# A change to a kernel

A Trainium2 kernel in Tile for eight cores. Each change is traced through the code before it is run; then its result is given, and at the end why.

## The inputs

From the reference program:

~~~python
D_MODEL = 1024
BATCH = 1
SEQ = 512
DEPTH = 1
GLA_HEADS = 4
GLA_DK = 64
GLA_DV = 128
GLA_LOWRANK = 16
GLA_TAU = 16.0
GLA_CHUNK = 64
MOBA_HEADS = 8
MOBA_DH = 64
MOBA_BLOCK = 256
MOBA_TOPK = 3
MOBA_QCHUNK = 128
REL_BUCKETS = 32
REL_MAX_DIST = 128
MEM_LEN = 256
MEM_HEADS = 4
MEM_DH = 128
N_GROUPS = 4
EXPERTS_PER_GROUP = 8
N_EXPERTS = N_GROUPS * EXPERTS_PER_GROUP
TOPK_IN_GROUP = 2
D_EXPERT = 512
MOE_BLOCK = 128
EPS = 1e-6
GLA_QK = GLA_HEADS * GLA_DK
GLA_V = GLA_HEADS * GLA_DV
MOBA_W = MOBA_HEADS * MOBA_DH
MEM_W = MEM_HEADS * MEM_DH
IN_SPLITS = (GLA_QK, GLA_QK, GLA_V, GLA_V, GLA_LOWRANK, MOBA_W, MOBA_W, MOBA_W, D_MODEL, D_MODEL)
D_IN = sum(IN_SPLITS)
SPLIT_POINTS = tuple(sum(IN_SPLITS[:i + 1]) for i in range(len(IN_SPLITS) - 1))
kernel_name = 'hybrid_gla_moba_hmoe_block'
_drawn_inputs = setup_float32
def setup_float32(seed: int = 0) -> dict:
    key = jax.random.key(0)
    ks = jax.random.split(key, 26)
    f32 = jnp.float32
    L = DEPTH
    def nrm(k, shape, scale):
        return jax.random.normal(k, shape, f32) * scale
    def gain(k, shape):
        return 1.0 + 0.02 * jax.random.normal(k, shape, f32)
    return {
        'x': nrm(ks[0], (BATCH, SEQ, D_MODEL), 1.0),
        'mem': nrm(ks[1], (BATCH, MEM_LEN, D_MODEL), 1.0),
        'g_mem': gain(ks[2], (D_MODEL,)),
        'rel_bias': nrm(ks[3], (REL_BUCKETS, MOBA_HEADS), 0.5),
        'g_mix': gain(ks[4], (L, D_MODEL)),
        'w_in': nrm(ks[5], (L, D_MODEL, D_IN), D_MODEL ** -0.5),
        'w_alpha_up': nrm(ks[6], (L, GLA_LOWRANK, GLA_QK), GLA_LOWRANK ** -0.5),
        'b_alpha': nrm(ks[7], (L, GLA_QK), 0.1),
        'g_gla_head': gain(ks[8], (L, GLA_HEADS, GLA_DV)),
        'w_proj_gla': nrm(ks[9], (L, GLA_V, D_MODEL), GLA_V ** -0.5),
        'w_proj_moba': nrm(ks[10], (L, MOBA_W, D_MODEL), MOBA_W ** -0.5),
        'w_out': nrm(ks[11], (L, D_MODEL, D_MODEL), D_MODEL ** -0.5),
        'g_cross': gain(ks[12], (L, D_MODEL)),
        'w_cq': nrm(ks[13], (L, D_MODEL, MEM_W), D_MODEL ** -0.5),
        'w_ckv': nrm(ks[14], (L, D_MODEL, 2 * MEM_W), D_MODEL ** -0.5),
        'w_co': nrm(ks[15], (L, MEM_W, D_MODEL), MEM_W ** -0.5),
        'g_moe': gain(ks[16], (L, D_MODEL)),
        'w_router_group': nrm(ks[17], (L, D_MODEL, N_GROUPS), D_MODEL ** -0.5),
        'b_router_group': nrm(ks[18], (L, N_GROUPS), 0.01),
        'w_router_expert': nrm(ks[19], (L, D_MODEL, N_EXPERTS), D_MODEL ** -0.5),
        'b_router_expert': nrm(ks[20], (L, N_EXPERTS), 0.01),
        'w_exp_gate': nrm(ks[21], (L, N_EXPERTS, D_MODEL, D_EXPERT), D_MODEL ** -0.5),
        'w_exp_up': nrm(ks[22], (L, N_EXPERTS, D_MODEL, D_EXPERT), D_MODEL ** -0.5),
        'w_exp_down': nrm(ks[23], (L, N_EXPERTS, D_EXPERT, D_MODEL), D_EXPERT ** -0.5),
        'g_final': gain(ks[24], (D_MODEL,)),
    }
def setup_float32(seed=0):
    import zlib
    import numpy as np
    out = dict(_drawn_inputs(seed))
    spreads = {}
    factors = {'g_mem': 6.391,
     'g_gla_head': 3.826,
     'g_cross': 8.0,
     'b_router_group': 22.688,
     'b_router_expert': 26.8,
     'g_final': 8.145,
     'g_moe': 8.0}
    for name, (base, spread) in spreads.items():
        noise = np.random.default_rng([zlib.crc32(name.encode()), seed]).standard_normal(out[name].shape)
        drawn = base * np.exp(spread * noise) if base else spread * noise
        out[name] = __import__('jax').numpy.asarray(drawn.astype(out[name].dtype))
    for name, factor in factors.items():
        out[name] = (out[name] * factor).astype(out[name].dtype)
    return out
def setup_inputs():
    return {k: jnp.asarray(v).astype(jnp.bfloat16) for k, v in setup_float32(0).items()}
~~~

## The kernel

This version passes the check below. Parts that the changes do not touch are left out, as marked.

~~~python
import contextlib
import math
import ml_dtypes
import numpy as np
import concourse.bass as bass
import concourse.tile as tile
from concourse import mybir
BF = mybir.dt.bfloat16
F32 = mybir.dt.float32
F32R = mybir.dt.float32r
I32 = mybir.dt.int32
U16 = mybir.dt.uint16
AF = mybir.ActivationFunctionType
ALU = mybir.AluOpType
AX = mybir.AxisListType
ds = bass.ds
EPS = 1e-6
GROUPS = [list(range(8))]
W8 = ("core_a", "core_b", "hbm")
W4 = ("core_a", "core_b")
NPRE = (2, 2)
BIG = 1e30
def input_shard_spec():
    return {
        "b_alpha": (None, W4),
        "w_alpha_up": (None, None, W4),
        "g_gla_head": (None, W4, "hbm"),
        "rel_bias": (None, W8),
        "w_ckv": (None, None, W8),
        "w_exp_gate": (None, W8, None, None),
        "w_exp_up": (None, W8, None, None),
        "w_exp_down": (None, W8, None, None),
    }
def _consts():
    c = np.zeros((128, 704), np.float32)
    k = np.arange(128)
    c[:, 0:128] = np.eye(128)
    c[:, 128:256] = (k[:, None] < k[None, :])
    same = (k[:, None] // 64) == (k[None, :] // 64)
    c[:, 256:384] = same & (k[:, None] <= k[None, :])
    c[:, 384:448] = np.arange(1, 65)[None, :]
    for b in range(4):
        c[k, 448 + 64 * b + 16 * b + k % 16] = 1.0
    return c.astype(ml_dtypes.bfloat16)
def _bucket_onehot():
    j = np.arange(640)
    d = 511 - j
    n = np.maximum(d, 0)
    nf = np.maximum(n, 1).astype(np.float32)
    large = 16 + (np.log(nf / np.float32(16)) / np.float32(math.log(8.0)) * np.float32(16)).astype(np.int32)
    large = np.minimum(large, 31)
    b = np.where(n < 16, n, large)
    e = np.zeros((33, 640), np.float32)
    ok = d >= 0
    e[b[ok], j[ok]] = 1.0
    e[32, ~ok] = 1.0
    return e.astype(ml_dtypes.bfloat16)
def kernel(tc, ins, outs, dbg=None):
    nc = tc.nc
    with contextlib.ExitStack() as ctx:
        ctx.enter_context(tc.manual_schedule(engines={mybir.EngineType.PE, mybir.EngineType.Activation, mybir.EngineType.DVE}))
        _body(ctx, tc, nc, ins, outs[0], dbg)
def _body(ctx, tc, nc, ins, out, dbg):
    V, A, G, P, S = nc.vector, nc.scalar, nc.gpsimd, nc.tensor, nc.sync
    pers = ctx.enter_context(tc.sbuf_pool(name="pers", bufs=1))
    ps = ctx.enter_context(tc.psum_pool(name="ps", bufs=8))
    def T(pool, shape, dt, name, tag=None):
        return pool.tile(shape, dt, name=name, tag=tag or name)
    def PS(shape, dt=F32, tag="b"):
        return ps.tile(shape, dt, name=tag, tag=tag, bufs=7 if tag == "b" else 1)
    def dump(name, ap):
        if dbg is not None and name in dbg:
            nc.sync.dma_start(dbg[name][:], ap)
    def after(inst, prev):
        tc.add_manual_dep(inst.ins, prev.ins.name, mybir.DependencyInfo(mybir.DependencyClass.NoSync, mybir.DependencyReason.DATA),
                          reason="activation table order")
    A.preload_act_table_set("natural_log_exp_and_others")
    pid = nc.partition_id()
    h2 = pid // 2
    cdram = nc.inline_tensor(_consts(), name="cst_in")
    edram = nc.inline_tensor(_bucket_onehot(), name="oneh_in")
    exa = ctx.enter_context(tc.sbuf_pool(name="exa", bufs=1))
    mid_cm = tc.sbuf_pool(name="mid", bufs=1, side="right")
    mid = mid_cm.__enter__()
    early_cm = tc.sbuf_pool(name="early", bufs=1)
    early = early_cm.__enter__()
    xs = T(early, [128, 4, 1024], BF, "xs", "xs")
    xd = ins["x"][0, :, :].rearrange("(i p) d -> p i d", p=128)
    for i in range(4):
        S.dma_start(xs[:, i, :], xd[:, i, :])
    gm8 = T(early, [8, 128], BF, "gm8")
    A.dma_start(gm8[:], ins["g_mix"][0, :].rearrange("(k p) -> k p", p=128))
    cb = T(pers, [128, 704], BF, "cb")
    A.dma_start(cb[:], cdram[:])
    rb = T(early, [33, 1], BF, "rb")
    V.memset(rb[32:33, :], -BIG)
    A.dma_start(rb[0:32, :], ins["rel_bias"][:])
    oneh = T(early, [33, 640], BF, "oneh")
    A.dma_start(oneh[:], edram[:])
    rows = T(early, [48, 128], BF, "rows")
    V.memset(rows[:], 0.0)
    wau_b = T(early, [80, 64], BF, "wau_b")
    G.dma_start(wau_b[64:80, :], ins["w_alpha_up"][0, :, :])
    G.dma_start(rows[40:41, 0:64], ins["b_alpha"][:])
    G.dma_start(rows[41:42, 0:64], ins["g_gla_head"][0, :, :])
    G.dma_start(rows[32:40, :], ins["g_mem"][:].rearrange("(k p) -> k p", p=128))
    for n, nm in enumerate(["g_cross", "g_moe"]):
        G.dma_start(rows[8 * n + 8:8 * n + 16, :], ins[nm][0, :].rearrange("(k p) -> k p", p=128))
    win = ins["w_in"][0, :, :].rearrange("(k p) c -> p k c", p=128)
    def wload(dst, off, n):
        S.dma_start(dst, win[:, :, ds(off, n)] if not isinstance(off, int) else win[:, :, off:off + n])
    wA = T(early, [128, 8, 128], BF, "wA")
    wB = T(early, [128, 8, 128], BF, "wB")
# ... lines 114 to 122 left out
    mems = T(early, [128, 2, 1024], BF, "mems")
    S.dma_start(mems[:], ins["mem"][0, :, :].rearrange("(i p) d -> p i d", p=128))
    wload(wV[:, :, 0:64], pid * 64 + 512, 64)
    wload(wV[:, :, 64:128], (h2 * 4 + 1 - pid) * 64 + 512, 64)
    wload(wV[:, :, 128:192], pid * 64 + 2576, 64)
    wck = T(early, [128, 8, 128], BF, "wck")
    xo = T(pers, [64, 1024], BF, "xo")
    wp = T(mid, [128, 8, 1024], BF, "wp")
    wo = T(mid, [128, 8, 1024], BF, "wo")
    wod = ins["w_out"][0, :, :].rearrange("(k p) n -> p k n", p=128)
    wcq = T(mid, [128, 8, 512], BF, "wcq")
    wco = T(mid, [128, 4, 1024], BF, "wco")
    wr = T(pers, [128, 8, 36], BF, "wr")
    brow = T(pers, [64, 36], BF, "brow")
    G.dma_start(brow[:, 0:4], ins["b_router_group"][:].to_broadcast([64, 4]))
    G.dma_start(brow[:, 4:36], ins["b_router_expert"][:].to_broadcast([64, 32]))
    gfr = T(pers, [128, 512], BF, "gfr")
    for n in range(2):
        G.dma_start(gfr[n * 64:n * 64 + 64, :], ins["g_final"][n * 512:(n + 1) * 512].unsqueeze(0).to_broadcast([64, 512]))
    wge = [T(exa, [128, 8, 512], BF, f"wge{e}") for e in range(NPRE[0])]
    wue = [T(exa, [128, 8, 512], BF, f"wue{e}") for e in range(NPRE[1])]
    wde = []
    def eload(e, which):
        t, nm = {"g": (wge, "w_exp_gate"), "u": (wue, "w_exp_up"), "d": (wde, "w_exp_down")}[which]
        S.dma_start(t[e][:], ins[nm][0, e, :, :].rearrange("(k p) n -> p k n", p=128))
    skb = T(early, [128, 640], F32, "skb", "O")
    skd = nc.dram_tensor("skew_scratch", [128, 640], F32)
    bfull = T(early, [128, 512], F32, "bfull", "bfull")
    def late_loads():
        S.dma_start(skd[:], skb[:])
        wload(wDE[:], pid * 256 + 3088, 256)
        S.dma_start(wck[:], ins["w_ckv"][0, :, :].rearrange("(k p) c -> p k c", p=128))
        S.dma_start(xo[:], ins["x"][0, ds(pid * 64, 64), :])
        S.dma_start(bfull[:], bass.AP(skd[:].tensor, 127, [[639, 128], [1, 512]]))
        for m, nm in enumerate(("w_proj_gla", "w_proj_moba")):
            for b in range(4):
                S.dma_start(wp[:, 4 * m + b, :], ins[nm][0, :, :].rearrange("(r b a) n -> b r a n", r=8, b=4)[b])
        for q in range(2):
            S.dma_start(wo[:, 4 * q:4 * q + 4, :], wod[:, 4 * q:4 * q + 4, :])
        S.dma_start(wcq[:], ins["w_cq"][0, :, :].rearrange("(k p) n -> p k n", p=128))
        S.dma_start(wco[:], ins["w_co"][0, :, :].rearrange("(k p) n -> p k n", p=128))
        S.dma_start(wr[:, :, 0:4], ins["w_router_group"][0, :, :].rearrange("(k p) n -> p k n", p=128))
        S.dma_start(wr[:, :, 4:36], ins["w_router_expert"][0, :, :].rearrange("(k p) n -> p k n", p=128))
        for e in range(2):
            if e < NPRE[0]:
                eload(e, "g")
            if e < NPRE[1]:
                eload(e, "u")
    onesb = T(pers, [128, 128], BF, "onesb")
    V.memset(onesb[:], 1.0)
    onesf = T(pers, [128, 128], F32, "onesf")
    V.memset(onesf[:], 1.0)
    onesr = T(pers, [128, 128], F32R, "onesr")
    V.tensor_copy(onesr[:], onesf[:])
    epst = T(pers, [128, 1], F32, "epst")
    V.memset(epst[:], EPS)
    idb = cb[:, 0:128]
    ub = cb[:, 128:256]
    idft = T(pers, [128, 128], F32, "idft")
    idf = idft[:]
    mskf = T(early, [128, 128], F32, "mskf")
    G.tensor_copy(mskf[:], cb[:, 256:384])
    sind = cb[:, 448:704].rearrange("p (b m) -> p b m", b=4)
    pairm = T(pers, [128, 128], F32, "pairm")
    for a in range(2):
        for b in range(2):
            G.tensor_copy(pairm[64 * a:64 * a + 64, 64 * b:64 * b + 64], cb[64 * a:64 * a + 64, 64 * a:64 * a + 64])
    wz = T(early, [128, 512], BF, "wz", "ssb")
    V.memset(wz[:], 0.0)
    def warm(n, wsrc=cb):
        pw = PS([128, 512])
        for i in range(n):
            P.matmul(pw[:], onesb[:], wsrc[:, 0:512], start=True, stop=True)
    def rstd_of(dst, src, n):
        parts = dst.shape[0]
        A.activation(dst, src, AF.Ln, bias=epst[0:parts, :], scale=1.0 / n)
        return A.activation(dst, dst, AF.Exp, scale=-0.5)
    warm(6, wz)
    vec = T(pers, [128, 48], F32, "vec")
    ss = T(early, [128, 6], F32, "ss")
    rs = T(early, [128, 6], F32, "rs")
    junk = T(early, [128, 1024], BF, "junk")
    junk2 = T(early, [128, 1024], BF, "junk2", "ks")
    def sumsq_a(col, src):
        A.activation(junk[:], src, AF.Square, accum_out=ss[:, col:col + 1])
    pv = PS([128, 8], BF)
    P.transpose(pv[:], gm8[:], idb[0:8, 0:8])
    sumsq_a(0, xs[:, 0, :])
    A.copy(vec[:, 0:8], pv[:])
    V.scalar_tensor_tensor(junk2[:], xs[:, 1, :], 1.0, xs[:, 1, :], op0=ALU.mult, op1=ALU.mult, accum_out=ss[:, 1:2])
    sumsq_a(2, xs[:, 2, :])
    V.tensor_copy(idft[:], idb)
    rbb = T(early, [33, 128], BF, "rbb")
    V.tensor_copy(rbb[:], rb[:].to_broadcast([33, 128]))
    xh = T(early, [128, 8, 512], BF, "xh")
    xl = T(early, [128, 8, 512], BF, "xl")
    pts = [PS([128, 2, 512], BF) for _ in range(4)]
    for i in range(4):
        for k in range(8):
            P.transpose(pts[k // 2][:, k % 2, i * 128:(i + 1) * 128], xs[:, i, k * 128:(k + 1) * 128], idb)
    pbk = [PS([128, 320]) for _ in range(2)]
    for n in range(2):
        P.matmul(pbk[n][:], rbb[:], oneh[:, n * 320:(n + 1) * 320], start=True, stop=True)
    KO = (0, 2, 4, 6, 1, 3, 5, 7)
    for k in KO:
        pt = pts[k // 2][:, k % 2, :]
        A.activation(xh[:, k, :], pt, AF.Copy, scale=vec[:, k:k + 1])
        V.scalar_tensor_tensor(xl[:, k, :], pt, vec[:, k:k + 1], xh[:, k, :], op0=ALU.mult, op1=ALU.subtract)
        if k == 4:
            A.copy(skb[:, 0:320], pbk[0][:])
            V.tensor_copy(skb[:, 320:640], pbk[1][:])
    late_loads()
    sumsq_a(3, xs[:, 3, :])
    rstd_of(rs[:, 0:4], ss[:, 0:4], 1024)
    def mmk(pp, w, m, k, n):
        P.matmul(pp[0:m, :], w[:, k, :], (xh, xl)[n][:, k, :], start=(k == 0 and n == 0), stop=(k == 7 and n == 1))
    pC = PS([128, 512], tag="q")
    pA = PS([128, 512])
# ... lines 241 to 243 left out
    def go(n, pp, w, m, seq):
        for _ in range(n):
            if seq:
                k, t = seq.pop(0)
                P.matmul(pp[0:m, :], w[:, k, :], (xh, xl)[t][:, k, :], start=(k == 0 and t == 0), stop=(k == 7 and t == 1))
    for j in range(9):
        go(2, pC, wC, 80, seqC)
        if j > 0:
            go(2, pA, wA, 128, seqA)
        if j == 6:
            prb = PS([128, 512])
            for i in range(4):
                P.matmul(prb[:, i * 128:(i + 1) * 128], rs[:, i:i + 1].to_broadcast([128, 128]), idf, start=True, stop=True)
            A.copy(rbc[:], prb[:])
            pv = PS([128, 48], BF)
# ... lines 259 to 278 left out
    A.activation(lab[:], pal[:], AF.Abs, bias=ba)
    A.activation(lab[:], lab[:], AF.Exp, scale=-1.0)
    A.activation(lab[:], lab[:], AF.Ln, bias=1.0)
    sr = T(early, [64, 512], F32, "sr")
    A.activation(sr[:], ra[0:64, :], AF.Exp, scale=-1.0)
    A.activation(sr[:], sr[:], AF.Ln, bias=1.0)
    A.activation(sr[:], sr[:], AF.Exp, scale=-1.0)
    G.tensor_tensor(sr[:], sr[:], ra[0:64, :], op=ALU.mult)
    la = T(early, [64, 512], F32, "la")
# ... lines 288 to 298 left out
    def vproj(i):
        pvv = PS([128, 192])
        for k in range(8):
            for n, xx in enumerate((xh, xl)):
                P.matmul(pvv[:], xx[:, k, i * 128:(i + 1) * 128], wV[:, k, :], start=(k == 0 and n == 0),
                         stop=(k == 7 and n == 1))
        A.activation(vg[:, i, :], pvv[:, 0:128], AF.Copy, scale=rs[:, i:i + 1])
        A.activation(vm[:, i, 0:64], pvv[:, 128:192], AF.Copy, scale=rs[:, i:i + 1])
    PT = T(early, [128, 4, 512], F32, "PT", "xs")
    ssb_ = T(early, [128, 4, 512], F32, "ssb", "ssb")
    ssb = [ssb_[:, i, :] for i in range(4)]
    nmx = T(early, [128, 4], F32, "nmx")
    def score(i):
        n = (i + 1) * 128
        pss = PS([128, 512])
        P.matmul(pss[:, 0:n], qs[64:128, i * 128:(i + 1) * 128], ks[64:128, 0:n], start=True, stop=True)
        V.tensor_tensor(ssb[i][:, 0:n], pss[:, 0:n], bfull[:, 512 - n:512], op=ALU.add)
        V.tensor_reduce(nmx[:, i:i + 1], ssb[i][:, 0:n], axis=AX.X, op=ALU.max, negate=True)
        A.activation(ssb[i][:, 0:n], ssb[i][:, 0:n], AF.Exp, bias=nmx[:, i:i + 1])
    def ptrans(i):
        ppt = PS([128, 4, 128])
        for j in range(i + 1):
            P.transpose(ppt[:, j, :], ssb[i][:, j * 128:(j + 1) * 128], idf)
        dst = PT[:, 0:i + 1, i * 128:(i + 1) * 128]
        if i % 2 == 0:
            A.copy(dst, ppt[:, 0:i + 1, :])
        else:
            V.tensor_copy(dst, ppt[:, 0:i + 1, :])
    t1 = T(early, [64, 8, 64], F32, "t1")
# ... lines 328 to 333 left out
    vproj(0)
    V.tensor_tensor(t1[:], bb[:], bb[:, :, 31:32].to_broadcast([64, 8, 64]), op=ALU.subtract)
    score(3)
    A.activation(e1[:], fl(t1), AF.Exp, scale=1.0 / 16)
    A.activation(e2[:], fl(t1), AF.Exp, scale=-1.0 / 16)
    V.tensor_tensor(t2[:], bb[:], bb[:, :, 63:64].to_broadcast([64, 8, 64]), op=ALU.subtract)
    vproj(1)
    V.tensor_tensor(e1[:], e1[:], qs[0:64, :], op=ALU.mult)
    V.tensor_tensor(e2[:], e2[:], ks[0:64, :], op=ALU.mult)
    A.activation(e4[:], fl(t2), AF.Exp, scale=-1.0 / 16)
    score(2)
    G.tensor_tensor(e4[:], e4[:], ks[0:64, :], op=ALU.mult)
    A.activation(fl(e3), fl(bb), AF.Exp, scale=1.0 / 16)
# ... lines 347 to 379 left out
    def gate(n, ks_):
        if n not in pzs:
            pzs[n] = PS([128, 512])
        for k in ks_:
            for m in range(2):
                P.matmul(pzs[n][:], wDE[:, k, n * 128:(n + 1) * 128], (xh, xl)[m][:, k, :], start=(k == 0 and m == 0),
                         stop=(k == 7 and m == 1))
    def gate_mul(n):
        zv = zsend[:, :, n, :]
        V.tensor_tensor(zv, pzs[n][:].rearrange("p (s c) -> p s c", s=8), rbc[:].rearrange("p (s c) -> p s c", s=8), op=ALU.mult)
        A.activation(zv, zv, AF.Exp, scale=-1.0)
    def gate_fin(n):
        zv = zsend[:, :, n, :]
        A.activation(zv, zv, AF.Ln, bias=1.0)
        A.activation(zv, zv, AF.Exp, scale=-1.0)
# ... lines 395 to 440 left out
    HQ = [(slice(q * 256, q * 256 + 256), slice(q * 4, q * 4 + 4)) for q in range(2)]
    gate_mul(1)
    for c, _ in HQ:
        A.activation(rcm[:, c], pom[64:128, c], AF.Ln)
    for c, _ in HQ:
# ... lines 446 to 452 left out
    def xchg(dst, src, **kw):
        with tc.collective(replica_groups=GROUPS, shared_outs=[dst], sems=1) as cc:
            (r,) = cc.sems
            inc = cc.remote_dma_broadcast_einops(dst, src, remote_sem=r, **kw)
            cc.wait_inc(r, inc, acquire=[dst])
    fsac = lambda t: t.rearrange("p s a c -> p s (a c)")
    with tc.collective(replica_groups=GROUPS, shared_outs=[orecv[:], zrecv[:]], sems=2) as cc:
        cc.remote_dma_broadcast_einops(fsac(orecv[:]), fsac(osend[:]), remote_sem=cc.sems[0], rearrange="R (b a) S c -> S (R a) b c", sizes={"a": 16})
        cc.remote_dma_broadcast_einops(fsac(zrecv[:]), fsac(zsend[:]), remote_sem=cc.sems[1], rearrange="R p S c -> S p R c")
        for i, dst in enumerate((orecv[:], fsac(zrecv[:]))):
            cc.wait_inc(cc.sems[i], 16, acquire=[dst])
    pmb = PS([128, 256])
    for i in range(2):
# ... lines 466 to 488 left out
    early_cm.__exit__(None, None, None)
    late = ctx.enter_context(tc.sbuf_pool(name="late", bufs=1, reuse_waits="tile"))
    wge += [T(late, [128, 8, 512], BF, f"wge{e}") for e in range(NPRE[0], 4)]
    wue += [T(late, [128, 8, 512], BF, f"wue{e}") for e in range(NPRE[1], 4)]
    wde += [T(late, [128, 4, 1024], BF, f"wde{e}") for e in range(4)]
    def hold(tiles, src):
        for t in tiles:
            G.tensor_copy(t[0:1, 0, 0:1], src)
# ... lines 497 to 499 left out
    for w, e in early_w:
        eload(e, w)
    def L(shape, dt, name):
        return T(late, shape, dt, name)
    HF = (slice(0, 4), slice(4, 8))
    def splith(dst, src, sl):
        A.copy(dst[0][:, sl, :], src)
        V.tensor_tensor(dst[1][:, sl, :], src, dst[0][:, sl, :], op=ALU.subtract)
    def tokmm(dst, w, cts, ks_, src, first, last):
        for j, ct in enumerate(cts):
            for k in ks_:
                for n in range(2):
                    P.matmul(dst[:, j, :], w[:, k, ct * 128:(ct + 1) * 128], src[n][:, k, :], start=(first and ct == cts[0] and k == ks_[0] and n == 0),
                             stop=(last and k == ks_[-1] and n == 1), skip_group_check=True)
    def gbc(n):
        return vec[:, 8 * n:8 * n + 8].unsqueeze(2).to_broadcast([128, 8, 64])
# ... lines 516 to 524 left out
    for h in HF:
        pg = PS([128, 4, 64])
        pm = PS([128, 4, 64])
        for j in range(4):
# ... lines 529 to 533 left out
            for c in range(4):
                for n in range(2):
                    f, l = (c == 0 and n == 0), (c == 3 and n == 1)
                    P.matmul(pm[:, j, :], wp[:, 4 + c, cs], orecv[:, c, 2 + n, :], start=f, stop=l)
        V.tensor_tensor(mg[:, h, :], pg[:], zall[:, h, :], op=ALU.mult)
# ... lines 539 to 541 left out
    for h in range(2):
        tokmm(px[h], wo, range(4 * h, 4 * h + 4), range(0, 4), mgs, False, False)
    x1 = L([128, 8, 64], F32, "x1")
    x1g = L([128, 8, 64], F32, "x1g")
    x1s = (L([128, 8, 64], BF, "x1h"), L([128, 8, 64], BF, "x1l"))
    sq1 = L([128, 8, 64], F32R, "sq1")
    for a, h in enumerate(HF):
        tokmm(px[a], wo, range(h.start, h.stop), range(4, 8), mgs, False, True)
        V.tensor_tensor(x1g[:, h, :], px[a][:], gbc(1)[:, h, :], op=ALU.mult)
        splith(x1s, x1g[:, h, :], h)
        A.activation(sq1[:, h, :], px[a][:], AF.Square)
        A.copy(x1[:, h, :], px[a][:])
    dump("x1", x1[:])
    pq = PS([128, 4, 64])
    pn = PS([128, 4, 64])
    tokmm(pq, wcq, range(4), range(0, 4), x1s, True, False)
    for a, h in enumerate(HF):
        P.matmul(pn[:].rearrange("p k t -> p (k t)"), onesr[:], sq1[:, h, :].rearrange("p k t -> p (k t)"), start=(a == 0), stop=(a == 1))
    tokmm(pq, wcq, range(4), range(4, 8), x1s, False, True)
    r1 = L([128, 64], F32, "r1")
    V.tensor_reduce(r1[:], pn[:].rearrange("p k t -> p t k"), axis=AX.X, op=ALU.add)
    rstd_of(r1[:], r1[:], 1024)
    px2 = [PS([128, 4, 64]) for _ in HF]
    def resid(a):
        P.matmul(px2[a][:].rearrange("p k t -> p (k t)"), idf, x1[:, HF[a], :].rearrange("p k t -> p (k t)"), start=True, stop=False,
                 skip_group_check=True)
    resid(0)
    qm = L([128, 4, 64], F32, "qm")
    V.scalar_tensor_tensor(qm[:], pq[:], 128.0 ** -0.5, r1[:].unsqueeze(1).to_broadcast([128, 4, 64]), op0=ALU.mult, op1=ALU.mult)
    mn = L([128, 2], F32, "mn")
    sm = L([128, 2], F32, "sm")
# ... lines 573 to 577 left out
    for a in range(2):
        for o in range(2):
            P.matmul(psc[a][o * 64:o * 64 + 64, :], qm[:, 2 * a + o, :], kvr[:, 2 * a + o, :], start=True, stop=True, skip_group_check=True)
        V.tensor_reduce(mn[:, a:a + 1], psc[a][:], axis=AX.X, op=ALU.max, negate=True)
        A.activation(pe[:, a, :], psc[a][:], AF.Exp, bias=mn[:, a:a + 1], accum_out=sm[:, a:a + 1])
    resid(1)
    for a in range(2):
        V.reciprocal(sm[:, a:a + 1], sm[:, a:a + 1])
        V.tensor_scalar(pe[:, a, :], pe[:, a, :], sm[:, a:a + 1], None, op0=ALU.mult)
        for m in range(2):
            P.transpose(ptp[a][:, m, :], pe[:, a, m * 128:(m + 1) * 128], idf)
        A.copy(pts_[0][:, 2 * a:2 * a + 2, :], ptp[a][:])
    for a in range(2):
        c = slice(2 * a, 2 * a + 2)
        V.tensor_tensor(pts_[1][:, c, :], ptp[a][:], pts_[0][:, c, :], op=ALU.subtract)
    for a in range(2):
        pov = PS([128, 2, 64])
        for o in range(2):
            vv = kvr[:, 4 + 2 * a + o, :].bitcast(BF)
            for n, (vo, po_) in enumerate(((0, 0), (256, 0), (0, 1))):
                for m in range(2):
                    P.matmul(pov[:, o, :], vv[:, vo + m * 128:vo + (m + 1) * 128], pts_[po_][:, 2 * a + m, o * 64:o * 64 + 64],
                             start=(m == 0 and n == 0), stop=(m == 1 and n == 2))
        splith(ovs, pov[:], slice(2 * a, 2 * a + 2))
    x2 = T(pers, [128, 8, 64], F32, "x2")
    x2g = L([128, 8, 64], F32, "x2g")
    x2s = (L([128, 8, 64], BF, "x2h"), L([128, 8, 64], BF, "x2l"))
# ... lines 605 to 608 left out
    for a in range(2):
        tokmm(px2[a], wco, range(4 * a, 4 * a + 4), range(0, 2), ovs, False, False)
    for a, h in enumerate(HF):
        tokmm(px2[a], wco, range(h.start, h.stop), range(2, 4), ovs, False, True)
        V.tensor_tensor(x2g[:, h, :], px2[a][:], gbc(2)[:, h, :], op=ALU.mult)
        A.copy(x2s[0][:, h, :], x2g[:, h, :])
        A.activation(sq2[:, h, :], px2[a][:], AF.Square)
    for h in HF:
        V.tensor_tensor(x2s[1][:, h, :], x2g[:, h, :], x2s[0][:, h, :], op=ALU.subtract)
    for h in HF:
        for k in range(h.start, h.stop):
            P.matmul(pr[:], x2s[0][:, k, :], wr[:, k, :], start=(k == 0), stop=False)
        for k in range(h.start, h.stop):
            P.matmul(pn2[:], sq2[:, k, :], onesr[:, 0:2], start=(k == 0), stop=(k == 7))
# ... lines 623 to 625 left out
    for k in range(8):
        P.matmul(pr[:], x2s[1][:, k, :], wr[:, k, :], start=False, stop=(k == 7))
    for k in range(4, 8):
        P.transpose(pht[:, k, :], x2s[0][:, k, :], idb)
    r2 = L([64, 1], F32, "r2")
    rstd_of(r2[:], pn2[:, 0:1], 1024)
    hsend = L([64, 1024], BF, "hsend")
    wsend = L([64, 32], BF, "wsend")
    lg = L([64, 36], F32, "lg")
    V.scalar_tensor_tensor(lg[:], pr[:], r2[:], brow[:], op0=ALU.mult, op1=ALU.add)
    def hput(n):
        A.activation(hsend[:, n * 512:(n + 1) * 512], pht[:].rearrange("p k c -> p (k c)")[:, n * 512:(n + 1) * 512], AF.Copy, scale=r2[:])
    hput(0)
    dump("lg", lg[:])
# ... lines 640 to 642 left out
    sg4 = L([64, 2], F32, "sg4")
    pen = L([64, 4], F32, "pen")
    V.tensor_scalar(pen[:], lg[:, 0:4], ngm[:], 0.0, op0=ALU.add, op1=ALU.is_lt)
    el = L([64, 4, 8], F32, "el")
    V.scalar_tensor_tensor(el[:], pen[:].unsqueeze(2).to_broadcast([64, 4, 8]), -BIG, lg[:, 4:36].rearrange("p (g e) -> p g e", g=4),
                           op0=ALU.mult, op1=ALU.add)
    elf = el[:].rearrange("p g e -> p (g e)")
    top = L([64, 8], F32, "top")
    V.max(top[:], elf)
    nv1 = L([64, 1], F32, "nv1")
    V.tensor_scalar(nv1[:], top[:, 0:1], -1.0, None, op0=ALU.mult)
    A.activation(ge4[:], lg[:, 0:4], AF.Exp, bias=ngm[:], accum_out=sg4[:, 0:1])
    ee = L([64, 32], F32, "ee")
    last_exp = A.activation(ee[:], elf, AF.Exp, bias=nv1[:])
    hput(1)
    after(A.preload_act_table_set("silu_and_others"), last_exp)
    wsel = L([64, 32], F32, "wsel")
    V.scalar_tensor_tensor(wsel[:], elf, top[:, 1:2], ee[:], op0=ALU.is_ge, op1=ALU.mult, accum_out=sg4[:, 1:2])
    V.reciprocal(sg4[:], sg4[:])
    V.tensor_scalar(wsend[:], wsel[:], sg4[:, 0:1], sg4[:, 1:2], op0=ALU.mult, op1=ALU.mult)
    for a, h in enumerate(HF):
        A.copy(x2[:, h, :], px2[a][:])
    dump("x2", x2[:])
    mid_cm.__exit__(None, None, None)
    moe = ctx.enter_context(tc.sbuf_pool(name="moe", bufs=1, side="right", reuse_waits="tile"))
    def M(shape, dt, name, tag=None):
        return T(moe, shape, dt, name, tag)
    hallh = M([128, 4, 1024], BF, "hallh", "hallh")
    hallw = M([128, 4, 32], BF, "hallw")
    with tc.collective(replica_groups=GROUPS, shared_outs=[hallh[:], hallw[:]], sems=3) as cc:
        for i, (dst, src) in ((0, (hallh[:, :, 0:512], hsend[:, 0:512])), (2, (hallw[:], wsend[:])),
                              (1, (hallh[:, :, 512:1024], hsend[:, 512:1024]))):
            cc.remote_dma_broadcast_einops(dst, src, remote_sem=cc.sems[i], repeat="R (b a) c -> S (R a) b c", sizes={"a": 16})
        for i, dst in ((2, hallw[:]), (0, hallh[:, :, 0:512]), (1, hallh[:, :, 512:1024])):
            cc.wait_inc(cc.sems[i], 16, acquire=[dst])
    warm(12)
    hold(wde, hallh[0:1, 0, 0:1])
    for e in range(4):
        eload(e, "d")
    mka = M([128, 4, 32], BF, "mka")
    V.tensor_scalar(mka[:], hallw[:], 0.0, None, op0=ALU.is_gt)
    mk = M([128, 4, 4], BF, "mk")
    V.tensor_copy(mk[:], mka[:, :, ds(pid * 4, 4)])
    wl = M([128, 4, 4], F32, "wl")
    V.tensor_copy(wl[:], hallw[:, :, ds(pid * 4, 4)])
    pp = PS([128, 4, 4])
    for b in range(4):
        for c in range(b + 1):
            P.matmul(pp[:, b, :], ub if c == b else onesb[:, 0:128], mk[:, c, :], start=(c == 0), stop=(c == b))
    posm = M([128, 4, 4], F32, "posm")
    posb = M([128, 4, 4], BF, "posb")
# ... lines 694 to 696 left out
    for b in range(4):
        P.matmul(pct[:], onesb[:, 0:1], mka[:, b, :], start=(b == 0), stop=(b == 3))
    warm(2)
    cmax = M([1, 1], F32, "cmax")
    cint = M([1, 1], I32, "cint")
# ... lines 702 to 707 left out
    pout = M([128, 4, 1024], BF, "pout")
    yrecv = M([128, 4, 1024], BF, "yrecv")
    def moe_slots():
        pxg = [PS([128, 2, 256]) for _ in range(4)]
        for b in range(4):
            V.tensor_tensor(sel[:, b], cb[:, 384:448].unsqueeze(1).to_broadcast([128, 4, 64]),
                            posb[:, b, :].unsqueeze(2).to_broadcast([128, 4, 64]), op=ALU.is_equal)
            G.tensor_tensor(selw[:, b], sel[:, b], wl[:, b, :].unsqueeze(2).to_broadcast([128, 4, 64]), op=ALU.mult)
            for k in range(8):
                P.matmul(pxg[k // 2][:, k % 2, :], hallh[:, b, k * 128:(k + 1) * 128], sel[:, b].rearrange("p e c -> p (e c)"),
                         start=(b == 0 and k % 2 == 0), stop=(b == 3), skip_group_check=True)
        for kp in range(4):
            if kp % 2 == 0:
                A.copy(xg[:, 2 * kp:2 * kp + 2, :], pxg[kp][:])
            else:
                V.tensor_copy(xg[:, 2 * kp:2 * kp + 2, :], pxg[kp][:])
        def up(e, kb):
            pgu = PS([128, 8, 64])
            for k0 in range(0, 8, kb):
                for ct in range(8):
                    w = (wge if ct < 4 else wue)[e]
                    for k in range(k0, k0 + kb):
                        P.matmul(pgu[:, ct, :], w[:, k, (ct % 4) * 128:(ct % 4 + 1) * 128], xg[:, k, e * 64:(e + 1) * 64],
                                 start=(k == 0 and ct == 0), stop=(k == 7), skip_group_check=True)
            sg = M([128, 4, 64], F32, f"sgl{e}", f"sgl{e % 2}")
            last = A.activation(sg[:], pgu[:, 0:4, :], AF.Silu)
            V.tensor_tensor(hid[e][:], sg[:], pgu[:, 4:8, :], op=ALU.mult)
            return last
        def down(pr_):
            for n in range(2):
                py = PS([128, 512])
                for f in range(4):
                    for e in (2 * pr_, 2 * pr_ + 1):
                        o = (e % 2) * 64
                        P.matmul(py[o:o + 64, :], hid[e][:, f, :], wde[e][:, f, n * 512:(n + 1) * 512], start=(f == 0),
                                 stop=(f == 3), skip_group_check=True)
                if n == 0:
                    A.copy(yy[pr_][:, n * 512:(n + 1) * 512], py[:])
                else:
                    V.tensor_copy(yy[pr_][:, n * 512:(n + 1) * 512], py[:])
        up(0, 2)
        pst = PS([128, 2, 4, 128], BF)
        for q in range(2):
            for b in range(4):
                P.transpose(pst[:, q, b, :], selw[:, b, 2 * q:2 * q + 2, :].rearrange("p e c -> p (e c)"), idb)
        V.tensor_copy(swt[:], pst[:])
        up(1, 8)
        up(2, 8)
        last = up(3, 8)
        down(0)
        down(1)
        return last
    def comb_mm(pc, b, n, q):
        P.matmul(pc[:], swt[:, q, b, :], yy[q][:, n * 512:(n + 1) * 512], start=(q == 0), stop=(q == 1))
    def combine(b, evac, pcs=None):
        if pcs is None:
            pcs = [PS([128, 512]) for _ in range(2)]
            for n in range(2):
                comb_mm(pcs[n], b, n, 0)
        for n in range(2):
            comb_mm(pcs[n], b, n, 1)
            evac(pout[:, b, n * 512:(n + 1) * 512], pcs[n][:], n)
    def ycopy(dst, src, n):
        A.copy(dst, src) if n == 0 else V.tensor_copy(dst, src)
    pf = PS([128, 512], tag="q")
    def give_back(compute, last):
        with tc.collective(replica_groups=GROUPS, shared_outs=[yrecv[:]], sems=4) as cc:
            pcs = {}
            for b in range(2 if compute else 0):
                pcs[b] = [PS([128, 512]) for _ in range(2)]
                for n in range(2):
                    comb_mm(pcs[b][n], b, n, 0)
            for b in range(4):
                if compute:
                    combine(b, ycopy, pcs.get(b))
                cc.remote_dma_broadcast_einops(yrecv[:, b, :], pout[:, b, :], remote_sem=cc.sems[b],
                                               rearrange="R (S a) c -> S (R a) c", sizes={"a": 16})
            if compute:
                for k in range(8):
                    o, c = (k // 4) * 64, (k % 4) * 128
                    P.matmul(pf[o:o + 64, c:c + 128], x2[:, k, :], idf, start=(k % 4 == 0), stop=False, skip_group_check=True)
            for b in range(4):
                cc.wait_inc(cc.sems[b], 16, acquire=[yrecv[:, b, :]])
                for n in range(2):
                    P.matmul(pf[n * 64:n * 64 + 64, :], sind[:, b, :], yrecv[:, b, n * 512:(n + 1) * 512], start=False,
                             stop=(b == 3 and last), skip_group_check=True)
    last_silu = moe_slots()
    V.tensor_reduce(cmax[:], pct[:], axis=AX.X, op=ALU.max)
    V.tensor_copy(cint[:], cmax[:])
    give_back(True, True)
    cv = nc.values_load(cint[:], min_val=0, max_val=512)
    after(A.preload_act_table_set("natural_log_exp_and_others"), last_silu)
    sq3 = M([128, 512], F32, "sq3")
    s3 = M([128, 1], F32, "s3")
    x3g = M([128, 512], F32, "x3g")
    r3 = M([128, 1], F32, "r3")
    def final_stats():
        pn3 = PS([128, 1])
        A.activation(sq3[:], pf[:], AF.Square, accum_out=s3[:])
        V.tensor_tensor(x3g[:], pf[:], gfr[:], op=ALU.mult)
        P.matmul(pn3[:], pairm[:], s3[:], start=True, stop=True)
        rstd_of(r3[:], pn3[:], 1024)
    with tc.If(cv > 64, preferred_fallthrough_block=False) as cond:
        V.memset(pout[:], 0.0)
        with tc.For_i(0, (cv - 1) // 64):
            V.tensor_scalar(posm[:], posm[:], -64.0, None, op0=ALU.add)
            V.tensor_copy(posb[:], posm[:])
            moe_slots()
            for b in range(4):
                combine(b, lambda dst, src, n: V.tensor_tensor(dst, src, dst, op=ALU.add))
        give_back(False, True)
        A.preload_act_table_set("natural_log_exp_and_others")
        final_stats()
    with cond.Else():
        final_stats()
    fsend = M([128, 512], BF, "fsend")
    A.activation(fsend[:, 0:256], x3g[:, 0:256], AF.Copy, scale=r3[:])
    V.tensor_scalar(fsend[:, 256:512], x3g[:, 256:512], r3[:], None, op0=ALU.mult)
    fall = M([128, 2, 8, 256], BF, "fall", "hallh")
    od = out[0].rearrange("(r p) (f n c) -> p f n r c", p=64, f=2, n=2)
    with tc.collective(replica_groups=GROUPS, shared_outs=[fall[:]], sems=2) as cc:
        for n in range(2):
            cc.remote_dma_broadcast_einops(fall[:, n], fsend[:, n * 256:(n + 1) * 256], remote_sem=cc.sems[n], repeat="R p c -> S p R c")
        for n in range(2):
            cc.wait_inc(cc.sems[n], 16, acquire=[fall[:, n]])
            for f in range(2):
                (S if f == 0 else A).dma_start(od[:, f, n], fall[f * 64:f * 64 + 64, n])
~~~

## The check

Each version is built for the chip and then run in the instruction-level simulator with its race detector on. The run must end, and the outputs must be finite and agree with the reference within bounds. A version can fail by a data race, a semaphore race, a deadlock, NaN or inf, wrong values, a read of memory that it has not written, or a refusal by the build. The simulator fills memory that was never written with NaN and refuses most reads of bytes that still belong to an earlier tile. Tile gives a tile its slot at its first write; tiles of one tag take their slots in the order in which the code first writes them, while other ready work may be reordered; a deadlock over slots is found when the kernel is built.

## Change 1, to the kernel above

~~~diff
--- before.py
+++ after.py
@@ -32,7 +32,7 @@
         "w_exp_down": (None, W8, None, None),
     }
 def _consts():
-    c = np.zeros((128, 704), np.float32)
+    c = np.zeros((128, 832), np.float32)
     k = np.arange(128)
     c[:, 0:128] = np.eye(128)
     c[:, 128:256] = (k[:, None] < k[None, :])
@@ -41,6 +41,7 @@
     c[:, 384:448] = np.arange(1, 65)[None, :]
     for b in range(4):
         c[k, 448 + 64 * b + 16 * b + k % 16] = 1.0
+    c[:, 704:832] = (k[:, None] % 32) == (k[None, :] % 32)
     return c.astype(ml_dtypes.bfloat16)
 def _bucket_onehot():
     j = np.arange(640)
@@ -67,7 +68,7 @@
     def T(pool, shape, dt, name, tag=None):
         return pool.tile(shape, dt, name=name, tag=tag or name)
     def PS(shape, dt=F32, tag="b"):
-        return ps.tile(shape, dt, name=tag, tag=tag, bufs=7 if tag == "b" else 1)
+        return ps.tile(shape, dt, name=tag, tag=tag, bufs=6 if tag == "b" else 2)
     def dump(name, ap):
         if dbg is not None and name in dbg:
             nc.sync.dma_start(dbg[name][:], ap)
@@ -90,7 +91,7 @@
         S.dma_start(xs[:, i, :], xd[:, i, :])
     gm8 = T(early, [8, 128], BF, "gm8")
     A.dma_start(gm8[:], ins["g_mix"][0, :].rearrange("(k p) -> k p", p=128))
-    cb = T(pers, [128, 704], BF, "cb")
+    cb = T(pers, [128, 832], BF, "cb")
     A.dma_start(cb[:], cdram[:])
     rb = T(early, [33, 1], BF, "rb")
     V.memset(rb[32:33, :], -BIG)
@@ -136,9 +137,8 @@
     brow = T(pers, [64, 36], BF, "brow")
     G.dma_start(brow[:, 0:4], ins["b_router_group"][:].to_broadcast([64, 4]))
     G.dma_start(brow[:, 4:36], ins["b_router_expert"][:].to_broadcast([64, 32]))
-    gfr = T(pers, [128, 512], BF, "gfr")
-    for n in range(2):
-        G.dma_start(gfr[n * 64:n * 64 + 64, :], ins["g_final"][n * 512:(n + 1) * 512].unsqueeze(0).to_broadcast([64, 512]))
+    gfr = T(pers, [128, 256], BF, "gfr")
+    G.dma_start(gfr[:], bass.AP(ins["g_final"][:].tensor, 0, [[256, 4], [0, 32], [1, 256]]))
     wge = [T(exa, [128, 8, 512], BF, f"wge{e}") for e in range(NPRE[0])]
     wue = [T(exa, [128, 8, 512], BF, f"wue{e}") for e in range(NPRE[1])]
     wde = []
@@ -183,10 +183,8 @@
     mskf = T(early, [128, 128], F32, "mskf")
     G.tensor_copy(mskf[:], cb[:, 256:384])
     sind = cb[:, 448:704].rearrange("p (b m) -> p b m", b=4)
-    pairm = T(pers, [128, 128], F32, "pairm")
-    for a in range(2):
-        for b in range(2):
-            G.tensor_copy(pairm[64 * a:64 * a + 64, 64 * b:64 * b + 64], cb[64 * a:64 * a + 64, 64 * a:64 * a + 64])
+    quadm = T(pers, [128, 128], F32, "quadm")
+    G.tensor_copy(quadm[:], cb[:, 704:832])
     wz = T(early, [128, 512], BF, "wz", "ssb")
     V.memset(wz[:], 0.0)
     def warm(n, wsrc=cb):
@@ -220,7 +218,7 @@
     for i in range(4):
         for k in range(8):
             P.transpose(pts[k // 2][:, k % 2, i * 128:(i + 1) * 128], xs[:, i, k * 128:(k + 1) * 128], idb)
-    pbk = [PS([128, 320]) for _ in range(2)]
+    pbk = [PS([128, 320], tag="q") for _ in range(2)]
     for n in range(2):
         P.matmul(pbk[n][:], rbb[:], oneh[:, n * 320:(n + 1) * 320], start=True, stop=True)
     KO = (0, 2, 4, 6, 1, 3, 5, 7)
@@ -655,7 +653,6 @@
     ee = L([64, 32], F32, "ee")
     last_exp = A.activation(ee[:], elf, AF.Exp, bias=nv1[:])
     hput(1)
-    after(A.preload_act_table_set("silu_and_others"), last_exp)
     wsel = L([64, 32], F32, "wsel")
     V.scalar_tensor_tensor(wsel[:], elf, top[:, 1:2], ee[:], op0=ALU.is_ge, op1=ALU.mult, accum_out=sg4[:, 1:2])
     V.reciprocal(sg4[:], sg4[:])
@@ -663,6 +660,7 @@
     for a, h in enumerate(HF):
         A.copy(x2[:, h, :], px2[a][:])
     dump("x2", x2[:])
+    after(A.preload_act_table_set("silu_and_others"), last_exp)
     mid_cm.__exit__(None, None, None)
     moe = ctx.enter_context(tc.sbuf_pool(name="moe", bufs=1, side="right", reuse_waits="tile"))
     def M(shape, dt, name, tag=None):
@@ -675,7 +673,13 @@
             cc.remote_dma_broadcast_einops(dst, src, remote_sem=cc.sems[i], repeat="R (b a) c -> S (R a) b c", sizes={"a": 16})
         for i, dst in ((2, hallw[:]), (0, hallh[:, :, 0:512]), (1, hallh[:, :, 512:1024])):
             cc.wait_inc(cc.sems[i], 16, acquire=[dst])
-    warm(12)
+    warm(6)
+    pf = [PS([128, 256], tag="q") for _ in range(2)]
+    for h in range(2):
+        for k in range(8):
+            o, c = (k // 2) * 32, (k % 2) * 128
+            P.matmul(pf[h][o:o + 32, c:c + 128], x2[:, k, 32 * h:32 * h + 32], idf, start=(k % 2 == 0), stop=False, skip_group_check=True,
+                     tile_position=(0, o))
     hold(wde, hallh[0:1, 0, 0:1])
     for e in range(4):
         eload(e, "d")
@@ -769,8 +773,7 @@
             evac(pout[:, b, n * 512:(n + 1) * 512], pcs[n][:], n)
     def ycopy(dst, src, n):
         A.copy(dst, src) if n == 0 else V.tensor_copy(dst, src)
-    pf = PS([128, 512], tag="q")
-    def give_back(compute, last):
+    def give_back(compute):
         with tc.collective(replica_groups=GROUPS, shared_outs=[yrecv[:]], sems=4) as cc:
             pcs = {}
             for b in range(2 if compute else 0):
@@ -782,32 +785,41 @@
                     combine(b, ycopy, pcs.get(b))
                 cc.remote_dma_broadcast_einops(yrecv[:, b, :], pout[:, b, :], remote_sem=cc.sems[b],
                                                rearrange="R (S a) c -> S (R a) c", sizes={"a": 16})
-            if compute:
-                for k in range(8):
-                    o, c = (k // 4) * 64, (k % 4) * 128
-                    P.matmul(pf[o:o + 64, c:c + 128], x2[:, k, :], idf, start=(k % 4 == 0), stop=False, skip_group_check=True)
             for b in range(4):
                 cc.wait_inc(cc.sems[b], 16, acquire=[yrecv[:, b, :]])
-                for n in range(2):
-                    P.matmul(pf[n * 64:n * 64 + 64, :], sind[:, b, :], yrecv[:, b, n * 512:(n + 1) * 512], start=False,
-                             stop=(b == 3 and last), skip_group_check=True)
+    fall = M([128, 2, 8, 256], BF, "fall", "hallh")
+    od = out[0].rearrange("(r f t) (q c) -> f q t r c", r=8, f=2, q=4)
+    fsend = M([128, 2, 256], BF, "fsend")
+    sq3 = M([128, 2, 256], F32, "sq3")
+    x3g = M([128, 2, 256], F32, "x3g")
+    s3 = M([128, 2], F32, "s3")
+    r3 = M([128, 2], F32, "r3")
+    def finish():
+        with tc.collective(replica_groups=GROUPS, shared_outs=[fall[:]], sems=2) as cc:
+            for h in range(2):
+                for b in (2 * h, 2 * h + 1):
+                    for q in range(4):
+                        P.matmul(pf[h][32 * q:32 * q + 32, :], sind[:, b, 32 * h:32 * h + 32], yrecv[:, b, q * 256:(q + 1) * 256],
+                                 start=False, stop=(b % 2 == 1), skip_group_check=True, tile_position=(0, 32 * q))
+                A.activation(sq3[:, h, :], pf[h][:], AF.Square, accum_out=s3[:, h:h + 1])
+                V.tensor_tensor(x3g[:, h, :], pf[h][:], gfr[:], op=ALU.mult)
+                pn3 = PS([128, 1])
+                P.matmul(pn3[:], quadm[:], s3[:, h:h + 1], start=True, stop=True)
+                rstd_of(r3[:, h:h + 1], pn3[:], 1024)
+                V.tensor_scalar(fsend[:, h, :], x3g[:, h, :], r3[:, h:h + 1], None, op0=ALU.mult)
+                cc.remote_dma_broadcast_einops(fall[:, h], fsend[:, h, :], remote_sem=cc.sems[h], repeat="R p c -> S p R c")
+            for h in range(2):
+                cc.wait_inc(cc.sems[h], 16, acquire=[fall[:, h]])
+                for q in range(4):
+                    (S if q % 2 == 0 else A).dma_start(od[h, q], fall[32 * q:32 * q + 32, h])
     last_silu = moe_slots()
     V.tensor_reduce(cmax[:], pct[:], axis=AX.X, op=ALU.max)
     V.tensor_copy(cint[:], cmax[:])
-    give_back(True, True)
+    give_back(True)
+    after(A.preload_act_table_set("natural_log_exp_and_others"), last_silu)
+    finish()
     cv = nc.values_load(cint[:], min_val=0, max_val=512)
-    after(A.preload_act_table_set("natural_log_exp_and_others"), last_silu)
-    sq3 = M([128, 512], F32, "sq3")
-    s3 = M([128, 1], F32, "s3")
-    x3g = M([128, 512], F32, "x3g")
-    r3 = M([128, 1], F32, "r3")
-    def final_stats():
-        pn3 = PS([128, 1])
-        A.activation(sq3[:], pf[:], AF.Square, accum_out=s3[:])
-        V.tensor_tensor(x3g[:], pf[:], gfr[:], op=ALU.mult)
-        P.matmul(pn3[:], pairm[:], s3[:], start=True, stop=True)
-        rstd_of(r3[:], pn3[:], 1024)
-    with tc.If(cv > 64, preferred_fallthrough_block=False) as cond:
+    with tc.If(cv > 64, preferred_fallthrough_block=False):
         V.memset(pout[:], 0.0)
         with tc.For_i(0, (cv - 1) // 64):
             V.tensor_scalar(posm[:], posm[:], -64.0, None, op0=ALU.add)
@@ -815,20 +827,6 @@
             moe_slots()
             for b in range(4):
                 combine(b, lambda dst, src, n: V.tensor_tensor(dst, src, dst, op=ALU.add))
-        give_back(False, True)
+        give_back(False)
         A.preload_act_table_set("natural_log_exp_and_others")
-        final_stats()
-    with cond.Else():
-        final_stats()
-    fsend = M([128, 512], BF, "fsend")
-    A.activation(fsend[:, 0:256], x3g[:, 0:256], AF.Copy, scale=r3[:])
-    V.tensor_scalar(fsend[:, 256:512], x3g[:, 256:512], r3[:], None, op0=ALU.mult)
-    fall = M([128, 2, 8, 256], BF, "fall", "hallh")
-    od = out[0].rearrange("(r p) (f n c) -> p f n r c", p=64, f=2, n=2)
-    with tc.collective(replica_groups=GROUPS, shared_outs=[fall[:]], sems=2) as cc:
-        for n in range(2):
-            cc.remote_dma_broadcast_einops(fall[:, n], fsend[:, n * 256:(n + 1) * 256], remote_sem=cc.sems[n], repeat="R p c -> S p R c")
-        for n in range(2):
-            cc.wait_inc(cc.sems[n], 16, acquire=[fall[:, n]])
-            for f in range(2):
-                (S if f == 0 else A).dma_start(od[:, f, n], fall[f * 64:f * 64 + 64, n])
+        finish()
~~~

### Trace

1. Inventory, in the diff's order.
- `_consts` and `cb` grow from 704 to 832 columns; columns 704:832 hold a mod-32 mask.
- `PS` gives tag "b" 6 buffers and "q" 2.
- `gfr` is [128,256], loaded by one four-way broadcast DMA.
- `pairm` becomes `quadm`, copied from `cb[:, 704:832]`.
- `pbk` moves to tag "q".
- The silu table preload moves after the `x2` copies.
- `warm(12)` becomes `warm(6)`. `pf` becomes two [128,256] "q" tiles, seeded from `x2` right after the hallh collective.
- `give_back` loses the seed and the `pf` matmuls.
- `fall` (tag "hallh"), `fsend`, `sq3`, `x3g`, `s3` and `r3` are declared before a new `finish()`. It holds the `pf` matmuls, statistics, exchange and output DMAs.
- `finish()` is called before `tc.If` and again at the end of the If body. The Else branch is gone.

2. Constants. The mask at (k,m) is 1 where k%32 == m%32. With partition = 32q+t, `quadm` sums the four q partials of token t and leaves the sum on all four. Each partial covers 256 features, 1024 in all, so `rstd_of(..., 1024)` fits. The copy is SBUF to SBUF on GpSimd, bf16 to F32, and `cb` is loaded by DMA first. Legal.

3. `gfr` load. The source AP is [4,32,256] with steps 256, 0, 1; the destination is [128,256]. Is a rank mismatch refused? The passing `wp[:, 4 * m + b, :]` load pairs a [128,1024] destination with an [8,16,1024] source whose leading dims cannot merge, so this form is accepted. Partition 32q+t receives `g_final[256q+c]`. The last element is 768+255 = 1023, in bounds. A source may repeat. Correct.

4. PSUM banks. 6 + 2 = 8, the whole of PSUM.
- "q" order in the printed lines: `pbk[0]`, `pbk[1]`, `pC`, `pf[0]`, `pf[1]`. The `pbk` tiles are read by the `skb` copies before the projections, so `pC` can get its slot.
- "b" in `give_back`: `pcs[0]` and `pcs[1]` take 4, and b=2 takes 2 more, 6 in total; b=3 reuses the slots freed after b=0's copies.
- `moe_slots`: `pxg` takes 4 beside the `pct` still held, then one `pgu` makes 6, and `pst` follows the release of `pxg`, so they fit.
- In the x1 section, `px` 2 plus `pg`, `pm` for two halves is 6.
- In the attention section, `px2` 2, `psc` 2, `ptp` 2 is 6, and `pov` follows the release of `psc`. Some allocations there (`psc`, `ptp`, `pr`, `pn2`, `pht`) are in omitted lines and are not judged.

5. `pf` seeding, h=0. k=0: o=0, c=0, start=True clears the bits of that bank in quadrant 0 and writes columns 0:128. k=1: same quadrant, c=128, start=False, bits clear, so it overwrites. k=2: o=32, start=True, quadrant 1 only. k=7: o=96, c=128. The Trainium skill's PSUM page says the zero region is bank times written quadrants, so no start disturbs another quadrant. The result at [32q+t, c] is x2 feature 256q+c of token 32h+t. `x2` is copied from `px2` before this. `tile_position=(0, o)` matches the output start partition and a row start of 0. Sound.

6. Accumulation. `sind[k, b, 16b + k%16] = 1`. For h=0, b=0 and 1 fill columns 0:16 and 16:32 of the slice 0:32; for h=1, b=2 and 3 fill 32:64. Every token is covered once. `yrecv[:, b, 256q:256q+256]` matches the quadrant's features. stop falls on odd b. `pf[0]` and `pf[1]` are separate banks, so reading `pf[0]` beside matmuls into `pf[1]` raises no conflict.

7. Output layout. `od[h, q]` is [32 t, 8 r, 256 c], at token 64r+32h+t and feature 256q+c. `fall[32q:32q+32, h]` is [32,8,256]. Equal and correct.

8. Tables. The silu preload comes after `last_exp` and after the copies; `hput(1)` is a Copy, and copy is filler in every set. The natural-log preload comes before `finish()`, whose `rstd_of` needs Ln and Exp. Closed.

9. Slots of the SBUF tag "hallh". `hallh = M([128, 4, 1024], BF, "hallh", "hallh")` and `fall = M([128, 2, 8, 256], BF, "fall", "hallh")` share one slot: the `moe` pool has `bufs=1`, and both take 8192 bytes per partition. `fall` takes the slot at its first write, the broadcast in the first `finish()`. That requires the release of `hallh`, which depends on all accessors of `hallh`. Who are they? `moe_slots()` reads `hallh[:, b, k * 128:(k + 1) * 128]` in its `pxg` matmuls. It is traced twice: once before `give_back(True)`, and once inside `with tc.For_i(0, (cv - 1) // 64)` under `tc.If(cv > 64, ...)`.

10. Does the second trace come before the first write of `fall`? In the former code it did: `fall` was first written after the whole If/Else. Now `finish()` precedes the If, so the write comes first and the If's `hallh` reads come later. The release of `hallh` therefore waits for the If block.

11. Can the If block be moved ahead of the first `finish()`? PE is in `manual_schedule`, so the `pf` and `pn3` matmuls of the first `finish()` stay ahead of the block's matmuls. The If is scheduled as one unit, and its body ends in another `finish()` that touches `fall`, `pf`, `s3` and `fsend`, all after the first call's accesses. So the block waits for the first `finish()`, whose write of `fall` waits for `hallh` to be released after the block. That is a cycle.

12. Does the runtime value of `cv` save it? About 32 tokens per expert are expected, so the branch probably never runs. The slot dependency is settled when the kernel is built and covers the traced body whatever the value is.

13. Remaining places. The second `finish()` adds only the new `yrecv` onto `pf` with start=False, leaving the earlier sum in place; the arithmetic is right. Other new SBUF growth is small, and `reuse_waits="tile"` does not remove the shared slot.

14. Weighing. Arithmetic, layouts, bits and tables hold. The certain fault is the single "hallh" slot: `fall` is written before the last traced reader of `hallh`. It is met at the build as a slot deadlock, ahead of any wrong or stale read at run time. Tighter "b" slots in omitted lines are a lesser risk of the same kind. The forecast is a deadlock.

Verdict before the run: it deadlocks (chance of passing: 6 in 100).

### Result

The version deadlocked.

~~~text
concourse.bass_interp.DeadlockException: Deadlock detected!
Tile fall_1448 (needed by I-1869, InstRemoteDMABroadcastHostgenTriggerAnt from kernel.py::798) is waiting for a slot of tag 'hallh' of pool 'moe' (bufs=1); all of that tag's slots are held by hallh_1362.
If the tiles on a line above must be live at the same time, raise bufs= for their tag or give some of them another tag.
Core 0, ins I-1886, InstRemoteDMABroadcastHostgenTriggerAnt from kernel.py::810 deadlocked waiting for instruction I-1869, InstRemoteDMABroadcastHostgenTriggerAnt from kernel.py::798 to complete in instruction I-1886
Core 0, ins I-1902, InstRemoteDMABroadcastHostgenTriggerAnt from kernel.py::810 deadlocked waiting for instruction I-1869, InstRemoteDMABroadcastHostgenTriggerAnt from kernel.py::798 to complete in instruction I-1902
Core 0, ins I-1902, InstRemoteDMABroadcastHostgenTriggerAnt from kernel.py::810 deadlocked waiting for instruction I-1886, InstRemoteDMABroadcastHostgenTriggerAnt from kernel.py::810 to start in instruction I-1902
Core 0, ins I-1903, InstRemoteWaitInc from kernel.py::812 deadlocked waiting for instruction I-1869, InstRemoteDMABroadcastHostgenTriggerAnt from kernel.py::798 to complete in instruction I-1903
Core 0, ins I-1903, InstRemoteWaitInc from kernel.py::812 deadlocked waiting for instruction I-1886, InstRemoteDMABroadcastHostgenTriggerAnt from kernel.py::810 to complete in instruction I-1903
Core 0, ins I-1903, InstRemoteWaitInc from kernel.py::812 deadlocked waiting for instruction I-1902, InstRemoteDMABroadcastHostgenTriggerAnt from kernel.py::810 to start in instruction I-1903
Core 0, ins I-1904, InstDMACopy from kernel.py::814 deadlocked waiting for instruction I-1869, InstRemoteDMABroadcastHostgenTriggerAnt from kernel.py::798 to complete in instruction I-1904
Core 0, ins I-1904, InstDMACopy from kernel.py::814 deadlocked waiting for instruction I-1903, InstRemoteWaitInc from kernel.py::812 to complete in instruction I-1904
[cut]
~~~

## Trying a fix

Steps 9 to 11 found this: `fall_1448`, needed by I-1869 (line 798), waits for `hallh_1362`, which holds the only slot. The printed message is cut. `fall` needs bytes outside `hallh`; idle `pout` supplies 8192 as a view, needing no new slot or space.

~~~diff
--- before.py
+++ after.py
@@ -788,5 +788,5 @@
             for b in range(4):
                 cc.wait_inc(cc.sems[b], 16, acquire=[yrecv[:, b, :]])
-    fall = M([128, 2, 8, 256], BF, "fall", "hallh")
+    fall = pout[:].rearrange("p b n -> p (b n)").rearrange("p (h r c) -> p h r c", h=2, r=8)
     od = out[0].rearrange("(r f t) (q c) -> f q t r c", r=8, f=2, q=4)
     fsend = M([128, 2, 256], BF, "fsend")
~~~

A view allocates nothing, so no release stands between the two calls of `finish()`. Exchange writes follow the sends that read `pout`; the later `memset` follows the output DMAs. The space total does not grow. The new risk is that peers write into a buffer that was a send source, so the collective must order them after those sends. The second exchange inside the If may also show a fault hidden so far. Chance of passing: 72 in 100.

The patched version passed the check.

The run confirms that moving `fall` off the "hallh" slot removes the deadlock; the patched version was not run on a chip. The patch cures the fault: `hallh` stays live through the If. It adds two orders: writes into `fall` must follow the sends from `pout`, and the If's `memset` must follow the output DMAs. The result does not show whether the If branch ran.

## Why change 1 failed

The deciding rule is that a tile's release depends on all its traced accessors. The message confirms the held slot; that the read inside the If keeps it held follows from the code, since the printed lines do not name that read. A read inside the If counts whatever value `cv` has. In the earlier kernel the same shared tag was safe because `fall` was first used after the whole If/Else, when no read of `hallh` was left.

On a chip. The build stops while the instructions are being ordered, so no program exists and nothing reaches a chip.

The trace in hindsight. The forecast was right, and steps 9 to 11 decided it.

Step 9 is false in "`fall` takes the slot at its first write, the broadcast in the first `finish()`". The waiting I-1869 carries the line of `with tc.collective(... shared_outs=[fall[:]], sems=2)`, while the broadcasts from `fsend` are I-1886 and I-1902. The slot is already needed when the collective opens.

Step 4 left `psc`, `ptp`, `pr`, `pn2` and `pht` unjudged because their lines are omitted. The patched version keeps the 6 + 2 split of the banks, the `gfr` load and the `pf` seeding, so the check accepts them together. The trace named no second fault, and the run showed none.

To carry over. When the first use of a tile is moved ahead of other code, such as an If or loop, list every tile that shares its tag and look for accesses to them in that code. A traced access there holds its tile's slot even if the branch never runs, and the moved tile can start only when one of the tag's `bufs` slots is free.
